# A change to a kernel

A Trainium2 kernel in Tile. Each change is traced through the code before it is run; then its result is given, and at the end why.

## The reference

~~~python
import jax, jax.numpy as jnp
from jax import lax
import numpy as np
D_MODEL = 1024
BATCH = 1
SEQ = 2048
DEPTH = 1
HEAD_DIM = 64
MIX_WIDTH = D_MODEL
FOX_HEADS = (MIX_WIDTH // 2) // HEAD_DIM
SWA_Q_HEADS = (MIX_WIDTH // 2) // HEAD_DIM
SWA_KV_HEADS = 2
SWA_GROUP = SWA_Q_HEADS // SWA_KV_HEADS
WINDOW = 128
Q_BLOCK = 128
ROPE_THETA = 10000.0
RMS_EPS = 1e-6
FOX_W = FOX_HEADS * HEAD_DIM
SWA_W = SWA_Q_HEADS * HEAD_DIM
SWA_KV_W = SWA_KV_HEADS * HEAD_DIM
IN_SIZES = (FOX_W, FOX_W, FOX_W, FOX_HEADS, FOX_W, SWA_W, SWA_KV_W, SWA_KV_W, SWA_W)
IN_WIDTH = FOX_W * 4 + FOX_HEADS + SWA_W * 2 + SWA_KV_W * 2
kernel_name = "hybrid_fox_swa_sink_parallel_heads"
def rms_norm(x, g):
    xf = x.astype(jnp.float32)
    y = xf * lax.rsqrt(jnp.mean(xf * xf, axis=-1, keepdims=True) + RMS_EPS)
    return (y * g.astype(jnp.float32)).astype(x.dtype)
def rope(x, positions):
    half = HEAD_DIM // 2
    inv_freq = ROPE_THETA ** (-jnp.arange(half, dtype=jnp.float32) / half)
    ang = positions.astype(jnp.float32)[..., None] * inv_freq
    cos = jnp.cos(ang)[:, :, None, :]
    sin = jnp.sin(ang)[:, :, None, :]
    xf = x.astype(jnp.float32)
    x1, x2 = xf[..., :half], xf[..., half:]
    return jnp.concatenate([x1 * cos - x2 * sin, x2 * cos + x1 * sin], axis=-1).astype(x.dtype)
def forgetting_attention(q, k, v, f_logit):
    B, S, H, d = q.shape
    nb = S // Q_BLOCK
    cum = jnp.cumsum(jax.nn.log_sigmoid(f_logit.astype(jnp.float32)), axis=1)
    cum = cum.transpose(0, 2, 1)
    kh = k.transpose(0, 2, 1, 3)
    vh = v.transpose(0, 2, 1, 3)
    q_blocks = q.transpose(0, 2, 1, 3).reshape(B, H, nb, Q_BLOCK, d).transpose(2, 0, 1, 3, 4)
    c_blocks = cum.reshape(B, H, nb, Q_BLOCK).transpose(2, 0, 1, 3)
    key_pos = jnp.arange(S)
    scale = d ** -0.5
    def one_block(args):
        qb, cb, n = args
        s = jnp.einsum('bhqd,bhkd->bhqk', qb, kh, preferred_element_type=jnp.float32) * scale
        s = s + cb[..., None] - cum[:, :, None, :]
        q_pos = n * Q_BLOCK + jnp.arange(Q_BLOCK)
        causal = key_pos[None, :] <= q_pos[:, None]
        s = jnp.where(causal, s, -jnp.inf)
        p = jax.nn.softmax(s, axis=-1)
        return jnp.einsum('bhqk,bhkd->bhqd', p.astype(vh.dtype), vh)
    out = lax.map(one_block, (q_blocks, c_blocks, jnp.arange(nb)))
    return out.transpose(1, 0, 3, 2, 4).reshape(B, S, H * d)
def sliding_window_sink_attention(q, k, v, sinks):
    B, S, _, d = q.shape
    nb = S // Q_BLOCK
    qb = q.reshape(B, nb, Q_BLOCK, SWA_KV_HEADS, SWA_GROUP, d)
    def with_prev(t):
        t = t.reshape(B, nb, Q_BLOCK, SWA_KV_HEADS, d)
        prev = jnp.pad(t[:, :-1], ((0, 0), (1, 0), (0, 0), (0, 0), (0, 0)))
        return jnp.concatenate([prev, t], axis=2)
    kk, vv = with_prev(k), with_prev(v)
    s = jnp.einsum('bnqhgd,bnshd->bnhgqs', qb, kk, preferred_element_type=jnp.float32) * (d ** -0.5)
    i = jnp.arange(Q_BLOCK)[:, None]
    j = jnp.arange(2 * Q_BLOCK)[None, :]
    rel = i + Q_BLOCK - j
    band = (rel >= 0) & (rel < WINDOW)
    valid_blk = (jnp.arange(nb)[:, None, None] > 0) | (j[None] >= Q_BLOCK)
    mask = band[None] & valid_blk
    s = jnp.where(mask[None, :, None, None], s, -jnp.inf)
    sink = jnp.broadcast_to(
        sinks.astype(jnp.float32).reshape(SWA_KV_HEADS, SWA_GROUP)[None, None, :, :, None, None],
        s.shape[:-1] + (1,))
    p = jax.nn.softmax(jnp.concatenate([s, sink], axis=-1), axis=-1)[..., :-1]
    out = jnp.einsum('bnhgqs,bnshd->bnqhgd', p.astype(vv.dtype), vv)
    return out.reshape(B, S, SWA_Q_HEADS * d)
def setup_inputs(seed: int = 0) -> dict:
    key = jax.random.key(seed)
    ks = jax.random.split(key, 12)
    x = jax.random.normal(ks[0], (BATCH, SEQ, D_MODEL), jnp.float32)
    c = jax.random.normal(ks[1], (BATCH, D_MODEL), jnp.float32)
    positions = jnp.broadcast_to(jnp.arange(SEQ, dtype=jnp.int32)[None, :], (BATCH, SEQ))
    w_ada = jax.random.normal(ks[2], (DEPTH, D_MODEL, 3 * D_MODEL), jnp.float32) * (0.5 * D_MODEL ** -0.5)
    b_ada = jax.random.normal(ks[3], (DEPTH, 3 * D_MODEL), jnp.float32) * 0.02
    g_pre = 1.0 + 0.1 * jax.random.normal(ks[4], (DEPTH, D_MODEL), jnp.float32)
    w_in = jax.random.normal(ks[5], (DEPTH, D_MODEL, IN_WIDTH), jnp.float32) * D_MODEL ** -0.5
    b_fgate = jax.random.uniform(ks[6], (DEPTH, FOX_HEADS), jnp.float32, 1.0, 4.0)
    sinks = jax.random.normal(ks[7], (DEPTH, SWA_Q_HEADS), jnp.float32)
    w_out = jax.random.normal(ks[8], (DEPTH, MIX_WIDTH, D_MODEL), jnp.float32) * MIX_WIDTH ** -0.5
    g_post = 1.0 + 0.1 * jax.random.normal(ks[9], (DEPTH, D_MODEL), jnp.float32)
    return {"x": x, "c": c, "positions": positions, "w_ada": w_ada, "b_ada": b_ada,
            "g_pre": g_pre, "w_in": w_in, "b_fgate": b_fgate, "sinks": sinks,
            "w_out": w_out, "g_post": g_post}
def reference(x, c, positions, w_ada, b_ada, g_pre, w_in, b_fgate, sinks, w_out, g_post):
    B, S, _ = x.shape
    split_points = [int(v) for v in np.cumsum(IN_SIZES)[:-1]]
    for l in range(DEPTH):
        mod = jax.nn.silu(c) @ w_ada[l] + b_ada[l]
        shift, scale, gate = jnp.split(mod, 3, axis=-1)
        h = rms_norm(x, g_pre[l]) * (1.0 + scale[:, None, :]) + shift[:, None, :]
        proj = h @ w_in[l]
        qa, ka, va, fa, za, qb, kb, vb, zb = jnp.split(proj, split_points, axis=-1)
        oa = forgetting_attention(
            qa.reshape(B, S, FOX_HEADS, HEAD_DIM),
            ka.reshape(B, S, FOX_HEADS, HEAD_DIM),
            va.reshape(B, S, FOX_HEADS, HEAD_DIM),
            fa + b_fgate[l])
        oa = oa * jax.nn.silu(za)
        qb = rope(qb.reshape(B, S, SWA_Q_HEADS, HEAD_DIM), positions)
        kb = rope(kb.reshape(B, S, SWA_KV_HEADS, HEAD_DIM), positions)
        ob = sliding_window_sink_attention(qb, kb, vb.reshape(B, S, SWA_KV_HEADS, HEAD_DIM), sinks[l])
        ob = ob * jax.nn.silu(zb)
        y = jnp.concatenate([oa, ob], axis=-1) @ w_out[l]
        x = x + gate[:, None, :] * rms_norm(y, g_post[l])
    return x
_drawn_inputs = setup_inputs
def setup_inputs(seed=0):
    import zlib
    import numpy as np
    out = dict(_drawn_inputs(seed))
    spreads = {}
    factors = {'sinks': 8.0}
    for name, (base, spread) in spreads.items():
        noise = np.random.default_rng([zlib.crc32(name.encode()), seed]).standard_normal(out[name].shape)
        drawn = base * np.exp(spread * noise) if base else spread * noise
        out[name] = __import__('jax').numpy.asarray(drawn.astype(out[name].dtype))
    for name, factor in factors.items():
        out[name] = (out[name] * factor).astype(out[name].dtype)
    return out
~~~

## The kernel

This version passes the check below. Parts that the changes do not touch are left out, as marked.

~~~python
import math
from contextlib import ExitStack
import concourse.bass as bass
import concourse.tile as tile
from concourse import mybir
from concourse.bass_isa import ReduceOp
from concourse.masks import make_identity
from concourse._compat import with_exitstack
F32 = mybir.dt.float32
F16 = mybir.dt.float16
BF16 = mybir.dt.bfloat16
I16 = mybir.dt.int16
# ... lines 13 to 16 left out
P = 128
S = 2048
D = 1024
KT = D // P
NB = S // P
CH = 512
NCH = S // CH
# ... lines 24 to 32 left out
XM, XR, VW = 66, 69, 129
# ... lines 34 to 54 left out
):
    nc = tc.nc
    V, A, G, PE, SP = nc.vector, nc.scalar, nc.gpsimd, nc.tensor, nc.sync
# ... lines 58 to 60 left out
    PSUM = bass.MemoryType.PSUM
    dram = ctx.enter_context(tc.tile_pool(name="dram", bufs=1, space=DRAM))
    bkx = ExitStack()
    ps_bk = bkx.enter_context(tc.tile_pool(name="ps_bk", bufs=1, space=PSUM, reuse_waits="tile"))
    psx = ExitStack()
    ps_x = psx.enter_context(tc.tile_pool(name="ps_x", bufs=5, space=PSUM, reuse_waits="tile"))
    const = ctx.enter_context(tc.tile_pool(name="const", bufs=1))
    small = ctx.enter_context(tc.tile_pool(name="small", bufs=4))
    o_d = [dram.tile([CH, D], F32, name="o_d0")] + [dram.tile([4, 2, P, D], F16, name=f"o_d{t}") for t in range(1, NCH)]
# ... lines 70 to 118 left out
    def early_pool(name, bufs):
        return early.enter_context(tc.tile_pool(name=name, bufs=bufs, side="right", reuse_waits="tile"))
# ... lines 121 to 124 left out
    hT = [(hpool if i < 2 else hlate).tile([P, 2, KT, CH], F16, name=f"hT{i}") for i in range(NCH)]
# ... lines 126 to 132 left out
    identh = const.tile([P, P], F16, name="identh")
# ... lines 134 to 169 left out
    def after(n, f):
        late.append([n, f])
    def tick():
        now = [f for n, f in late if n <= 1]
        late[:] = [[n - 1, f] for n, f in late if n > 1]
        for f in now:
            f()
# ... lines 177 to 179 left out
    def w_load(key, pieces, eng=None):
        raw = wpool.tile([P, KT, P], F32, tag="wraw", name=f"wr_{key}")
        o = 0
        for col0, n in pieces:
            (eng or G).dma_start(raw[:, :, o:o + n], w_in0[:, col0:col0 + n].rearrange("(k p) n -> p k n", p=P))
            o += n
        wq[key] = [raw]
    def w_load_kv():
# ... lines 188 to 191 left out
        load(G, 0, OFF_KB, 2 * P)
        return lambda: load(SP, 2 * P, OFF_FA, 8)
    def w_max(key):
# ... lines 195 to 198 left out
        G.dma_start(md[:], mx[:])
        wq[key].append(md)
    def w_back(key):
        mxr = mxp.tile([P, P], F32, tag="mxr", name="mxr")
        G.dma_start(mxr[:], wq[key].pop().rearrange("p o -> (p o)").partition_broadcast(P))
# ... lines 204 to 220 left out
    def w_high(key):
# ... lines 222 to 224 left out
        if key[:2] == "va":
            j = int(key[2:])
            if j % 2 == 0:
                wv[j // 2] = fx["wv"].tile([P, 2, KT, 2 * P], F16, tag="whl", name=f"wh_va{j}")
# ... lines 229 to 231 left out
        else:
            whl = pool.tile([P, 2, KT, width], F16, tag="whl", name=f"wh_{key}")
        A.activation(whl[:, 0, :, 0:raw.shape[-1]], raw[:], AF.Identity, scale=sw[:])
        wq[key].append(whl)
    def w_low(key, part, parts=2):
        raw, pw, sw, whl = wq[key]
        ks = slice(KT * part // parts, KT * (part + 1) // parts)
        c_ = slice(0, raw.shape[-1])
        V.scalar_tensor_tensor(whl[:, 1, ks, c_], raw[:, ks], sw[:], whl[:, 0, ks, c_], op0=ALU.mult, op1=ALU.subtract)
        if part == parts - 1:
# ... lines 242 to 247 left out
    def o_store(on, pool, ci, rows_, cols_, eng, lag):
        if ci == 0:
            eng.dma_start(o_d[0][rows_, cols_].rearrange("(u p) c -> p u c", p=P), on)
            return
        u0, u1 = rows_.start // P, rows_.stop // P
        oh = pool.tile([P, u1 - u0, 2, on.shape[-1]], F16, tag="oh", name="oh")
        def low():
            V.tensor_tensor(oh[:, :, 1], on, oh[:, :, 0], op=ALU.subtract)
            eng.dma_start(o_d[ci][u0:u1, :, :, cols_].rearrange("u n p c -> p (u n) c"),
                          oh[:].rearrange("p u n c -> p (u n) c"))
        after(lag, lambda: A.activation(oh[:, :, 0], on, AF.Copy))
        after(lag + 1, low)
# ... lines 260 to 295 left out
    def proj_units(key, ci, evac):
        st_ = {}
        def unit(k):
# ... lines 299 to 301 left out
            for n, (a, b) in enumerate(((0, 0), (0, 1), (1, 0))):
                PE.matmul(ps, whl[:, a, k, :], hT[ci][:, b, k, :],
# ... lines 304 to 307 left out
    def value_units(p, ci, vt):
        st_ = {}
        def unit(n_):
# ... lines 311 to 314 left out
            for k in range(2 * (n_ % 4), 2 * (n_ % 4) + 2):
                for n, (a, b) in enumerate(((0, 0), (1, 0), (0, 1))):
                    PE.matmul(ps[:, (u % 2) * 2 * P:(u % 2 + 1) * 2 * P], hT[ci][:, a, k, u * P:(u + 1) * P],
                              wv[p][:, b, k, :], start=(k == 0 and n == 0), stop=(k == KT - 1 and n == 2))
            if n_ % 8 == 7:
                t0, heads = 4 * ci + 2 * m, slice(4 * p, 4 * p + 4)
                hi, lo = vt[:, t0:t0 + 2, heads, 0:64], vt[:, t0:t0 + 2, heads, 65:VW]
                pv4 = ps.rearrange("p (t h d) -> p t h d", t=2, h=4)
                after(1, lambda: A.activation(hi, pv4, AF.Copy, scale=PS_SCALE))
                def low():
                    for t in range(2):
                        V.scalar_tensor_tensor(lo[:, t], pv4[:, t], PS_SCALE, hi[:, t],
                                               op0=ALU.mult, op1=ALU.subtract)
                    release(st_[m])
                after(2, low)
        return [lambda n=n: unit(n) for n in range(16)]
    def evac_z(kt, key, ci):
        def evac(ps, free):
            t = op_.tile([P, CH], F32, tag="tz", name="tz")
            def mul():
                V.scalar_tensor_tensor(t[:], t[:], 1.0, ps, op0=ALU.add, op1=ALU.mult)
                free()
                G.dma_start(z_d[kt, :, ci * CH:(ci + 1) * CH], t[:])
            after(1, lambda: A.activation(t[:], ps, AF.Tanh, scale=czs[key][:]))
            after(2, mul)
# ... lines 340 to 347 left out
    def squares(ci, us=range(4), eng=None):
        if ci not in rstd:
            rstd[ci] = sm(4, "ss"), sm(4, "rst")
        for u in us:
            junk = hst.tile([P, D], BF16, tag="junk", name="junk", bufs=1)
            x_, sum_ = xt[ci * 4 + u], rstd[ci][0][:, u:u + 1]
            if eng is None:
                A.activation(junk[:], x_, AF.Square, accum_out=sum_)
            else:
                eng.scalar_tensor_tensor(junk[:], x_, 1.0, x_, op0=ALU.mult, op1=ALU.mult, accum_out=sum_)
    def root(ci, us=slice(0, 4)):
        ss, rst = (t[:, us] for t in rstd[ci])
        rv = sm(4, "rs_v")[:, us]
        G.tensor_scalar(rv, ss, 1.0 / D, EPS, op0=ALU.mult, op1=ALU.add)
        G.tensor_tensor(rst, rv, mhalf[:].broadcast_to([P, us.stop - us.start]), op=ALU.pow)
    def normal(ci, us=range(4), eng=None):
        for u in us:
            t, r = ci * 4 + u, rstd[ci][1][:, u:u + 1]
            if eng is A:
                A.activation(xt[t], xt[t], AF.Copy, scale=r)
            else:
                V.tensor_scalar(xt[t], xt[t], r, None, op0=ALU.mult)
    def turn(ci, k, px=None, us=range(4), hi_a=False):
        px = px or ps_x.tile([P, CH], F32, tag="x", name="px")
        def turned_(us):
            for u in us:
                PE.transpose(px[:, u * P:(u + 1) * P], xt[ci * 4 + u][:, k * P:(k + 1) * P], ident[:])
        turned_(us)
        hf = hst.tile([P, CH], F32, tag="hf", name="hf")
        hi, lo = hT[ci][:, 0, k, :], hT[ci][:, 1, k, :]
        def scaled():
            for dst in ([hi] if k % 2 == 0 or hi_a else []) + [hf[:]]:
                A.activation(dst, px[:], AF.Identity, scale=Gp[:, k:k + 1], bias=Shp[:, k:k + 1])
        def split():
            if k % 2 and not hi_a:
                V.tensor_copy(hi, hf[:])
            V.tensor_tensor(lo, hf[:], hi, op=ALU.subtract)
        return scaled, split, turned_
    def turn_x(ci, k):
        scaled, split, _ = turn(ci, k)
        after(1, scaled)
        after(2, split)
# ... lines 390 to 400 left out
    with ExitStack():
# ... lines 402 to 416 left out
        A.dma_start(rows[0:8], g_pre[0].rearrange("(k p) -> k p", p=P))
        A.dma_start(rows[8:32], b_ada[0].rearrange("(k p) -> k p", p=P))
# ... lines 419 to 426 left out
        PE.transpose(bk[0][:, 0:KT + 1], rowc[:], ident[0:KT + 1, 0:KT + 1])
# ... lines 428 to 432 left out
        A.activation(th[:], colc[:, 0:8], AF.Tanh, scale=0.5)
# ... lines 434 to 437 left out
        PE.transpose(bk[2][:, 0:4 * KT], rows[:], ident[0:32, 0:32])
        PE.matmul(bk[1][:], sel[:].rearrange("g a b -> g (a b)"), posf[:], start=True, stop=True)
# ... lines 440 to 443 left out
        def ada_mm(half, lhsT, rows_, begin, end):
            for n in range(2):
                PE.matmul(pm[half][n][:], lhsT, rows_[:, n * CH:(n + 1) * CH], start=begin, stop=end)
# ... lines 447 to 471 left out
        G.affine_select(dm32[:], zero[:], [[-1, P]], ALU.is_ge, NEG, base=0, channel_multiplier=1)
        dm32t = st.tile([P, P], F32, name="dm32t")
        G.affine_select(dm32t[:], zero[:], [[1, P]], ALU.is_ge, NEG, base=0, channel_multiplier=-1)
        G.affine_select(triu[:], ones[:], [[1, P]], ALU.is_ge, 0.0, base=0, channel_multiplier=-1)
        A.activation(dmask[:], dm32[:], AF.Copy)
        A.activation(dmaskT[:], dm32t[:], AF.Copy)
# ... lines 478 to 491 left out
        V.tensor_tensor(kl[:], kl[:], kh[:], op=ALU.subtract)
        rest, parts = TWO_PI, []
        for _ in range(3):
            e = math.floor(math.log2(rest))
            q = 2.0 ** (e - 11)
            part = math.floor(rest / q) * q
            parts.append(part)
            rest -= part
        for kk in (kh, kl):
            V.scalar_tensor_tensor(ang[:], kk[:], -parts[0], ang[:], op0=ALU.mult, op1=ALU.add)
        for kk in (kh, kl):
            G.tensor_scalar(tm[:], kk[:], -parts[1], None, op0=ALU.mult)
            G.tensor_tensor(ang[:], ang[:], tm[:], op=ALU.add)
# ... lines 505 to 507 left out
        PE.transpose(bk[0][0:5, 0:P], mx5[:], ident[:])
# ... lines 509 to 514 left out
        PE.matmul(bk[0][:, P:P + 5], ones[0:5, :], dg5[:], start=True, stop=True)
# ... lines 516 to 552 left out
        normal(0, (0, 1), A)
# ... lines 554 to 564 left out
        A.activation(sp_[:], ang[:], AF.Sin)
        A.activation(sn_[:], sp_[:], AF.Copy, scale=-1.0)
        V.scalar_tensor_tensor(kh[:], ang[:], -1.0, ang[:], op0=ALU.mult, op1=ALU.max)
        V.tensor_scalar(kh[:], kh[:], -1.0, math.pi / 2, op0=ALU.mult, op1=ALU.add)
        A.activation(cs_[:], kh[:], AF.Sin)
        A.activation(th[:], colc[:, 0:8], AF.Tanh, scale=0.5)
# ... lines 571 to 577 left out
        normal(0, (2, 3), A)
# ... lines 579 to 596 left out
        for k in range(KT):
# ... lines 598 to 609 left out
            if k == 4:
                fm = ps_x.tile([P, CH], F32, tag="x", name="fm")
                PE.matmul(fm[:, 0:P], ones[:], dgf, start=True, stop=True)
# ... lines 613 to 630 left out
    def open_fox():
        nonlocal abp
        xlx.close()
        abp = swa_pool("abp", 4)
        early.close()
        fxv = right.enter_context(tc.tile_pool(name="fxv", bufs=1, side="right", reuse_waits="tile"))
        vt = fx["vt"] = fxv.tile([P, NB, 8, VW], F16, name="vt")
        fx["wv"] = right.enter_context(tc.tile_pool(name="wv", bufs=1, side="right", reuse_waits="tile"))
        fx["lk"] = fxv.tile([P, LW], F16, name="lk")
        fx["lq"] = [fxv.tile([P, LW], F16, name=f"lq{n}") for n in range(2)]
        fx["cst"] = cst = fxv.tile([P, XR], F16, name="cst")
        fx["crow"] = fxv.tile([P, P], F16, name="crow")
        for ap, val in ((vt[:, :, :, 64:65], 1.0), (cst[:], 0.0), (fx["lk"][:], 0.0), (fx["lq"][0][:], 0.0),
# ... lines 644 to 646 left out
    def const_turn():
        px = bk[bank()][:]
        PE.matmul(px[0:XR, 0:P], fx["cst"][:], identh[:], start=True, stop=True)
        after(1, lambda: A.activation(fx["crow"][64:XR, :], px[64:XR, 0:P], AF.Copy))
# ... lines 651 to 654 left out
    def va_group(p, ci):
        if (p, ci) not in va_made:
            va_made[p, ci] = value_units(p, ci, fx["vt"])
        return va_made[p, ci]
    swa = ExitStack()
    def swa_pool(name, bufs, **kw):
        return swa.enter_context(tc.tile_pool(name=name, bufs=bufs, reuse_waits="tile", **kw))
    op_ = swa_pool("op", 3)
    onp = swa_pool("onp", 2)
    stp = swa_pool("stp", 2)
    kvp = swa_pool("kvp", 1)
    swt = swa_pool("swt", 1)
    fap = swa_pool("fap", 1)
# ... lines 668 to 670 left out
    kst = [kvp.tile([P, 2, S], F16, name=f"kst{g}") for g in range(2)]
    vb = kvp.tile([P, NB, 2, P], F16, name="vb")
    def evac_rope(ci, finish, pool):
        cols_ = slice(ci * CH, (ci + 1) * CH)
        def evac(ps, free):
# ... lines 676 to 678 left out
            stg = (pool or abp).tile([P, 2, CH], F16, tag="st", name="stb")
            def copy():
                A.activation(qf[:], ps, AF.Copy, scale=PS_SCALE)
# ... lines 682 to 686 left out
            def low():
                V.tensor_tensor(stg[:, 1, :], qc[:], stg[:, 0, :], op=ALU.subtract)
                finish(stg)
            after(1, copy)
            after(2, cos)
# ... lines 692 to 694 left out
            after(7, sine)
            after(8, lambda: A.activation(stg[:, 0, :], qc[:], AF.Copy))
            after(9, low)
# ... lines 698 to 706 left out
    def vb_units(ci):
        st_ = {}
        def unit(n_):
# ... lines 710 to 714 left out
            for k in range(4 * (n_ % 2), 4 * (n_ % 2) + 4):
                for n, (a, b) in enumerate(((0, 0), (1, 0), (0, 1))):
                    PE.matmul(ps, hT[ci][:, a, k, u * P:(u + 1) * P], whl[:, b, k, :],
                              start=(k == 0 and n == 0), stop=(k == KT - 1 and n == 2))
            if n_ % 4 == 3:
                t0, n = 4 * ci + 2 * (u // 2), st_[u // 2]
                ps2 = bk[n][:, 0:2 * VB].rearrange("p (t c) -> p t c", t=2)
                def high():
                    for h in range(2):
                        A.activation(vb[:, t0:t0 + 2, h, 0:64], ps2[:, :, 64 * h:64 * h + 64], AF.Copy, scale=PS_SCALE)
                def low():
                    for h in range(2):
                        V.scalar_tensor_tensor(vb[:, t0:t0 + 2, h, 64:128], ps2[:, :, 64 * h:64 * h + 64], PS_SCALE,
                                               vb[:, t0:t0 + 2, h, 0:64], op0=ALU.mult, op1=ALU.subtract)
# ... lines 729 to 731 left out
                after(1, high)
                after(2, low)
        return [lambda n=n: unit(n) for n in range(8)]
    def gates():
# ... lines 736 to 739 left out
        def logs():
            A.activation(na[:], na[:], AF.Exp)
            A.activation(na[:], na[:], AF.Ln, bias=1.0)
        def total():
            V.scalar_tensor_tensor(nf[:], nf[:], 0.0, na[:], op0=ALU.max, op1=ALU.add)
        def sums():
# ... lines 746 to 748 left out
            PE.matmul(pc[:, 0:P], triu[:], lsf, start=True, stop=True)
            PE.matmul(pc[:, P:2 * P], ones[:], lsf, start=True, stop=True)
# ... lines 751 to 770 left out
        after(1, logs)
        after(3, total)
# ... lines 773 to 778 left out
    class Pair:
        def __init__(self, j, i):
            self.j, self.i, self.g = j, i, j // 2
            self.blocks = [(i + e, max(i + e - 1, 0), 1 + min(i + e, 1)) for e in range(2)]
        def scores(self):
            self.pss = ps_s.tile([P, 2, CH], F32, tag="s", name="pss")
            q = ab[self.j, self.i // 4]
            for e, (i, k0, nk) in enumerate(self.blocks):
                qo, o = (i % 4) * P, e * 2 * P + (2 - nk) * P
                for n, (a, b) in enumerate(((0, 0), (0, 1), (1, 0))):
                    for h in range(2):
                        r = slice(64 * h, 64 * h + 64)
                        PE.matmul(self.pss[:, h, o:o + nk * P], q[r, a, qo:qo + P],
                                  kst[self.g][r, b, k0 * P:(i + 1) * P], start=(n == 0), stop=(n == 2))
        def maxima(self):
            key = f"qb{self.j}"
            s4 = self.pss[:].rearrange("p h (e c) -> p e h c", e=2)
            if self.i == 0:
                V.memset(s4[:, 0, :, 0:P], LOWEST)
            V.copy_predicated(s4[:, :, :, P:2 * P], dmask[:].bitcast(I16).unsqueeze(1).unsqueeze(1).broadcast_to([P, 2, 2, P]),
                              s4[:, :, :, 0:P])
            V.tensor_copy(s4[:, :, :, P - 1:P], snd[key][:].unsqueeze(1).unsqueeze(3).broadcast_to([P, 2, 2, 1]))
            self.s4 = s4[:, :, :, P - 1:2 * P]
            m = sm(4, "b_m")
            V.tensor_reduce(m[:].rearrange("p (e h) -> p e h", e=2), self.s4, axis=AX.X, op=ALU.max)
            self.nb = sm(4, "b_nb")
            V.tensor_scalar(self.nb[:], m[:], nscl[key][:], LIFT, op0=ALU.mult, op1=ALU.add)
        def exps(self):
            key = f"qb{self.j}"
            self.rs = sm(4, "b_rs")
            self.sm_ = sws.tile([P, 4, P + 1], F32, tag="ss", name="sm_")
            for n in range(4):
                A.activation(self.sm_[:, n], self.s4[:, n // 2, n % 2], AF.Exp, scale=scl[key][:],
                             bias=self.nb[:, n:n + 1], accum_out=self.rs[:, n:n + 1])
        def turn(self):
            px = ps_t.tile([P, 4, P], F32, tag="t", name="pxb")
            for n in range(4):
                PE.transpose(px[:, n, :], self.sm_[:, n, 1:P + 1], ident[:])
            even = (8 * self.j + self.i // 2) % 2 == 0
            self.ptt = [ptp.tile([P, 2, 4, P], F16, tag=f"pt{b}", name="ptb") if even else
                        stp.tile([P, 2, CH], F16, tag="st", name="ptb") for b in range(2)]
            ptt = [t[:].rearrange("p a (n c) -> p a n c", n=4) if not even else t[:] for t in self.ptt]
            self.ptt = ptt
            fold = ptp.tile([P, 2, 4, P], F16, tag="fo", name="fold")
            def split():
                A.activation(fold[:, 0], px[:], AF.Copy)
                V.tensor_tensor(fold[:, 1], px[:], fold[:, 0], op=ALU.subtract)
                self.rinv = sm(4, "b_ri")
                V.reciprocal(self.rinv[:], self.rs[:])
                for n in range(2):
                    G.affine_select(ptt[0][:, n], fold[:, n], [[0, 4], [-1, P]], ALU.is_ge, 0.0,
                                    base=-1, channel_multiplier=1)
                    G.affine_select(ptt[1][:, n], fold[:, n], [[0, 4], [1, P]], ALU.is_ge, 0.0,
                                    base=0, channel_multiplier=-1)
            after(1, split)
        def pv(self):
            j, i = self.j, self.i
            po = ps_pv.tile([P, 4, 64], F32, tag="pv", name="pob")
            for e, (i_, k0, nk) in enumerate(self.blocks):
                for h in range(2):
                    for b in range(nk):
                        for n, (pp_, vv) in enumerate(((0, 0), (0, 1), (1, 0))):
                            PE.matmul(po[:, 2 * e + h, :], self.ptt[b + 2 - nk][:, pp_, 2 * e + h, :],
                                      vb[:, k0 + b, self.g, 64 * vv:64 * vv + 64],
                                      start=(b == 0 and n == 0), stop=(b == nk - 1 and n == 2))
            def out_():
                on = onp.tile([P, 2, P], F32, tag="on", name="on")
                V.tensor_tensor(on[:].rearrange("p e (h d) -> p (e h) d", h=2), po[:],
                                self.rinv[:].unsqueeze(2).broadcast_to([P, 4, 64]), op=ALU.mult)
                o_store(on[:], onp, i // 4, slice((i % 4) * P, (i % 4 + 2) * P), slice((4 + j) * P, (5 + j) * P), G, 1)
            after(1, out_)
    pkeys, punits = [], []
    def add(key, us):
        if key in ("va01", "va23"):
            for j in key[2:]:
                add(f"va{j}", [])
        elif key not in pkeys and key not in ("kb", "vb"):
            at = len(punits) - {"za3": 4}.get(key, 20 if key[:2] == "za" else 0)
            for n, (lead, f) in enumerate(((42, lambda: w_load(key, pieces(key))), (31, lambda: w_max(key)),
                                           (21, lambda: w_back(key)), (12, lambda: w_scale(key)),
                                           (9, lambda: w_high(key)), (7, lambda: w_low(key, 0)),
                                           (5, lambda: w_low(key, 1)), (4, lambda: w_done(key)))):
                if n >= 4 and key[:2] in ("qk", "za"):
                    lead -= 1
                if n < 4 and key == "qb0":
                    lead += (16, 14, 12, 4)[n]
                if key[:2] in ("zb", "va"):
                    lead += {"va0": 26, "va2": 26, "zb3": 18}.get(key, 8)
                if n == 0 and key in ("qk1", "za0"):
                    lead += 8
                if key == "zb1":
                    lead = at - (6, 42, 48, 67, 71, 73, 75, 77)[n]
                if key == "zb0":
                    if n >= 3:
                        events.setdefault((11, 11, 13, 14, 15)[n - 3], []).append(f)
                else:
                    events.setdefault(max(at - lead, n), []).append(f)
# ... lines 876 to 880 left out
    for kind, j in (("zb", 0), ("zb", 1), ("zb", 2), ("va", 0), ("zb", 3), ("va", 1)):
# ... lines 882 to 884 left out
        else:
            others += [(key, proj_units(key, ci, evac_z(4 + j, key, ci))) for ci in range(NCH)]
    def at_slice(n, f):
        events.setdefault(n, []).append(f)
    def z_all():
        PE.matmul(bk[2][:, 0:P], ones[:], dgz[:], start=True, stop=True)
# ... lines 891 to 900 left out
    for ci in range(NCH):
# ... lines 902 to 952 left out
    def evac_qk(hd, ci):
        cols_ = slice(ci * CH, (ci + 1) * CH)
        def evac(ps, free):
            T = Ts[hd % 2]
            stg = stp.tile([P, 2, CH], F16, tag="st", name="stq")
            def lo():
                V.scalar_tensor_tensor(stg[:, 1, :], ps, PS_SCALE, stg[:, 0, :], op0=ALU.mult, op1=ALU.subtract)
# ... lines 960 to 964 left out
            after(1, lambda: A.activation(stg[:, 0, :], ps, AF.Copy, scale=PS_SCALE))
            after(2, lo)
# ... lines 967 to 970 left out
        j, ci = hd // 2, 2 * (hd % 2) + n
        return proj_units(f"za{j}", ci, evac_z(j, f"za{j}", ci))
    for ci in range(NCH):
# ... lines 974 to 978 left out
    for hd in range(1, 7):
        for part in range(6):
            if part in (3, 5):
                add(f"za{(hd - 1) // 2}", za_units(hd - 1, (part - 3) // 2))
            else:
                add(f"qk{hd}", qk_units(hd, (0, 1, 2, 0, 3)[part]))
# ... lines 985 to 987 left out
    N_OPEN = len(punits)
    for n in (2, 3):
        add("qk7", qk_units(7, n))
    N_LAST = len(punits)
    for n in range(2):
        add("za3", za_units(7, n))
    windows = [Pair(j, i) for j in range(4) for i in range(0, NB, 2)]
    pos = [0]
    def fill(n, each=None):
        for _ in range(n):
            for f in events.pop(pos[0], []):
                f()
            punits[pos[0]]()
            pos[0] += 1
            if each:
                each()
    cnt = [0]
    def tick2():
        cnt[0] += 1
        if cnt[0] % 2 == 0:
            tick()
    with swa_order:
        fill(N_PRO - 4, tick2)
        psx.close()
        sws = swa_pool("sws", 2)
        ptp = swa_pool("ptp", 1)
        ps_s = swa_pool("ps_s", 1, space=PSUM)
        ps_t = swa_pool("ps_t", 1, space=PSUM)
        ps_pv = swa_pool("ps_pv", 1, space=PSUM)
        wsp = swa_pool("wsp", 2)
        wss, wst = sm(16, "a_m"), sm(2, "wst")
        wsq = {}
        base = N_PRO
        NW = len(windows)
        windows[0].scores()
        windows[0].maxima()
        fill(2, tick2)
        windows[0].exps()
        fill(2, tick2)
        for n, wd in enumerate(windows):
            goal = base + (N_SWA - base) * (n + 1) // NW
            todo = goal - pos[0]
            part = [todo * (m + 1) // 4 - todo * m // 4 for m in range(4)]
            tick()
            if n:
                wd.maxima()
            fill(part[0])
            if n:
                windows[n - 1].turn()
            tick()
            if n:
                wd.exps()
            fill(part[1])
            tick()
            if n > 1:
                windows[n - 2].pv()
            fill(part[2])
            tick()
            fill(part[3])
            if n + 1 < NW:
                windows[n + 1].scores()
            if n:
                A.activation(wsq[n - 1][:], wsq[n - 1][:], AF.Square, accum_out=wss[:, (n - 1) % 16:(n - 1) % 16 + 1])
            if n == 16:
                V.tensor_reduce(wst[:, 0:1], wss[:], axis=AX.X, op=ALU.add)
            wsq[n] = wsp.tile([P, 2 * P], F32, tag="wsq", name="wsq")
            SP.dma_start(wsq[n][:], w_out0[n // 4 * P:(n // 4 + 1) * P, n % 4 * 2 * P:(n % 4 + 1) * 2 * P])
        tick()
        fill(5)
        windows[NW - 1].turn()
        tick()
        fill(5)
        windows[NW - 2].pv()
        tick()
        fill(6)
        windows[NW - 1].pv()
        tick()
        tick()
        A.activation(wsq[NW - 1][:], wsq[NW - 1][:], AF.Square, accum_out=wss[:, 15:16])
        V.tensor_reduce(wst[:, 1:2], wss[:], axis=AX.X, op=ALU.add)
        wsum = sm(1, "w_mx2")
        V.tensor_reduce(wsum[:], wst[:], axis=AX.X, op=ALU.add)
    swa.close()
    swx.close()
    fox = ExitStack()
    def fox_pool(name, bufs, **kw):
        return fox.enter_context(tc.tile_pool(name=name, bufs=bufs, reuse_waits="tile", **kw))
    ps_st = fox_pool("ps_st", 1, space=PSUM)
    ps_po = fox_pool("ps_po", 1, space=PSUM)
    ps_bx = fox_pool("ps_bx", 1, space=PSUM)
    bk += [ps_bx.tile([P, CH], F32, name=f"bk{n}") for n in (3, 4)]
    order_ += [3, 4]
    foxl, foxo = ExitStack(), ExitStack()
    op_ = foxl.enter_context(tc.tile_pool(name="opa", bufs=2, reuse_waits="tile"))
    stp = foxl.enter_context(tc.tile_pool(name="stpa", bufs=3, reuse_waits="tile"))
    fxq = fox_pool("fxq", 1, side="right")
    gat = fox_pool("gat", 1, side="right")
    fxr = fox_pool("fxr", 3, side="right")
    cmask = gat.tile([P, CH], BF16, name="cmask")
    fxs = ExitStack()
    fxp = fxs.enter_context(tc.tile_pool(name="fxp", bufs=3, side="right", reuse_waits="tile"))
    fxh = fxs.enter_context(tc.tile_pool(name="fxh", bufs=3, side="right", reuse_waits="tile"))
    gacc = gat.tile([P, D], F32, name="gacc")
    gw = {}
    def gate_load(k):
        gw[k] = gat.tile([P, D], F32, tag="gw", name=f"gw{k}")
        src = {KT: b_ada[0, 2 * D:3 * D].partition_broadcast(P), KT + 1: g_post[0].partition_broadcast(P)}
        G.dma_start(gw[k][:], src[k] if k in src else w_ada0[k * P:(k + 1) * P, 2 * D:3 * D])
    def gate_use(k):
# ... lines 1097 to 1100 left out
        elif k == KT:
            for n in range(2):
                cc = slice(n * CH, (n + 1) * CH)
                pg = bk[bank()][:]
                PE.matmul(pg, ones[:], gacc[:, cc], start=True, stop=True)
# ... lines 1106 to 1113 left out
    def ext_rows(cols, w, places):
        px = bk[bank()][:]
        PE.matmul(px[0:LW, 0:P], cols, identh[:], start=True, stop=True)
        rw = fxr.tile([48, P], F16, tag="rw", name="rw")
        def put():
            A.activation(rw[0:w, :], px[0:w, 0:P], AF.Copy)
            for c0, n, dst in places:
                SP.dma_start(dst, rw[c0:c0 + n, :])
        after(1, put)
    vt, lk, lq = fx["vt"], fx["lk"], fx["lq"]
    Ts = [fxq.tile([P, 4, S], F16, name=f"T{n}") for n in range(2)]
# ... lines 1125 to 1139 left out
    def max_units(hd, ci):
        T = Ts[hd % 2]
        def seg(u, pc):
# ... lines 1143 to 1148 left out
            PE.matmul(mx[:, :w], T[0:XM, 0, i * P:(i + 1) * P], T[0:XM, 2, pc * CH:pc * CH + w],
                      start=True, stop=True)
            if pc < ci:
                V.tensor_reduce(m3[:, u, pc:pc + 1], mx[:, :w], axis=AX.X, op=ALU.max)
            else:
                V.tensor_tensor_reduce(mx[:, :w], mx[:, :w], cmask[:, CH - w:], scale=1.0, scalar=2 * NEG,
                                       op0=ALU.add, op1=ALU.max, accum_out=m3[:, u, pc:pc + 1])
        def rows():
            m3 = mxt.pop((hd, ci))[:].rearrange("p (u c) -> p u c", u=4)
            if ci:
                m4 = sm(4, "a_m4")
                V.tensor_reduce(m4[:], m3[:, :, 0:ci + 1], axis=AX.X, op=ALU.max)
                m4 = m4[:]
            else:
                m4 = m3[:, :, 0]
            lq_ = lq[ci % 2]
            V.tensor_scalar(lq_[:, 0:4], m4, -1.0 / XA, None, op0=ALU.mult)
            mr = sm(4, "a_mr")
            V.scalar_tensor_tensor(mr[:], lq_[:, 0:4], XA, m4, op0=ALU.mult, op1=ALU.add)
            V.tensor_scalar(lq_[:, 4:8], mr[:], -1.0 / XB, None, op0=ALU.mult)
        def ext():
            ext_rows(lq[ci % 2][:], 8,
                     [(0, 8, T[66:68, 0, ci * CH:(ci + 1) * CH])])
        us = [lambda u=u, pc=pc: seg(u, pc) for u in range(4) for pc in range(ci + 1)]
        us[-1] = lambda f=us[-1]: (f(), rows())
        return us, ext
    class Step:
        def __init__(self, hd, ci, blocks, first, last):
            self.hd, self.ci, self.first, self.last = hd, ci, first, last
            self.blocks, o = [], 0
            for b in blocks:
                u0 = max(0, b - 4 * ci)
                self.blocks.append((b, u0, o))
                o += CH - u0 * P
            self.w = o
        def scores(self):
            T, ci = Ts[self.hd % 2], self.ci
            self.st = ps_st.tile([P, 2 * CH], F32, tag="st", name="sta")
            for b, u0, o in self.blocks:
                w = CH - u0 * P
                kb_ = slice(b * P, (b + 1) * P)
                qc = slice(ci * CH + u0 * P, (ci + 1) * CH)
                diag = b >= 4 * ci
                PE.matmul(self.st[:, o:o + w], T[:, 3, kb_], T[:, 1, qc], start=True, stop=False)
                PE.matmul(self.st[:, o:o + w], T[0:XR, 2, kb_], T[0:XR, 0, qc], start=False, stop=not diag)
                if diag:
                    PE.matmul(self.st[:, o:o + P], identb[:], dmaskT[:], start=False, stop=True)
        def exp32(self):
            self.p32 = fxp.tile([P, 2 * CH], F32, tag="p32", name="p32")
            A.activation(self.p32[:, :self.w], self.st[:, :self.w], AF.Exp, scale=scl[f"qk{self.hd}"][:], bias=lift[:])
        def high(self):
            self.ph = fxh.tile([P, 2, 2 * CH], F16, tag="ph", name="pha")
            A.activation(self.ph[:, 0, :self.w], self.p32[:, :self.w], AF.Copy)
        def low(self):
            V.tensor_tensor(self.ph[:, 1, :self.w], self.p32[:, :self.w], self.ph[:, 0, :self.w], op=ALU.subtract)
        def pv(self):
            hd, ph = self.hd, self.ph
            if self.first:
                self.po_[0] = ps_po.tile([P, 4, 65], F32, tag="po", name="poa")
            po = self.po_[0]
            for n, (b, u0, o) in enumerate(self.blocks):
                for u in range(u0, 4):
                    pq = slice(o + (u - u0) * P, o + (u - u0 + 1) * P)
                    PE.matmul(po[:, u, :], ph[:, 0, pq], vt[:, b, hd, 0:65],
                              start=(self.first and n == 0 and u == 0), stop=False)
                    PE.matmul(po[:, u, 0:64], ph[:, 0, pq], vt[:, b, hd, 65:VW], start=False, stop=False)
                    PE.matmul(po[:, u, :], ph[:, 1, pq], vt[:, b, hd, 0:65], start=False,
                              stop=(self.last and n == len(self.blocks) - 1))
            if self.last:
                rinv = sm(4, "a_ri")
                V.reciprocal(rinv[:], po[:, :, 64])
                on = op_.tile([P, 4, 64], F32, tag="ona", name="ona")
                V.tensor_tensor(on[:], po[:, :, 0:64], rinv[:].unsqueeze(2).broadcast_to([P, 4, 64]), op=ALU.mult)
                if hd == 7 and self.ci == 0:
                    for t in range(2):
                        G.tensor_copy(outs[t].o[:, 7 * 64:8 * 64], on[:, t, :])
                o_store(on[:], op_, self.ci, slice(0, CH), slice(hd * 64, (hd + 1) * 64), SP, 1 if hd == 7 else 2)
        po_ = {}
    steps = []
    for hd in range(8):
        for ci in range(NCH):
            bl = [[b, b + 1] for b in range(0, 4 * ci + 4, 2)]
            steps += [Step(hd, ci, b, n == 0, n == len(bl) - 1) for n, b in enumerate(bl)]
    NS = len(steps) // 8
    munits, ext = [], None
    for hd in range(8):
        for ci in range(NCH):
            us, ext2 = max_units(hd, ci)
            munits += us[:4] + ([ext] if ext else []) + us[4:]
            ext = ext2
    munits += [lambda: None] * 6 + [ext]
    M_HEAD, M_LEAD, PV_LAG = 44, 34, 2
    def w_slot(n):
        return oio["w"][:, n // KT, n % KT, :]
    def open_out():
# ... lines 1244 to 1247 left out
        op_ = foxo.enter_context(tc.tile_pool(name="opo", bufs=2, reuse_waits="tile"))
        stp = Quarters(fx["wv"].tile([P, 2, KT, 2 * P], F16, tag="whl", name="sv"))
        oio["w"] = wo.tile([P, 2, KT, D], F16, name="wohl")
# ... lines 1251 to 1265 left out
    def w_out_split(m):
        k, cc = m % KT, slice((m // KT) * CH, (m // KT + 1) * CH)
        raw, hi = w_raw.pop(m), w_slot(k)[:, cc]
        A.activation(hi, raw[:], AF.Copy, scale=wsc[:, k:k + 1])
        V.scalar_tensor_tensor(w_slot(8 + k)[:, cc], raw[:], wsc[:, k:k + 1], hi, op0=ALU.mult, op1=ALU.subtract)
# ... lines 1271 to 1274 left out
        def tile(self, shape, dtype, **kw):
            v = self.flat[:, self.n * HALF:(self.n + 1) * HALF]
            self.n = (self.n + 1) % 4
            if dtype == F32:
                return v.bitcast(F32)
            if dtype == BF16:
                v = v.bitcast(BF16)
            return v.rearrange("p (a b) -> p a b", a=shape[1])
    class Out:
# ... lines 1284 to 1307 left out
        def turn(self, lag, sq=2):
            if self.t < 4:
                px = [bk[bank()][:].rearrange("p (k n) -> p k n", k=4) for _ in range(2)]
                for k in range(KT):
                    PE.transpose(px[k // 4][:, k % 4, :], self.o[:, k * P:(k + 1) * P], ident[:])
            self.hl = wpool.tile([P, 2, KT, P], F16, tag=("whl", "wraw")[self.t % 2], name="oz")
            self.sc = sm(1, "w_pw")
            hi, lo = self.hl[:, 0], self.hl[:, 1]
            gs = sm(1, "w_mx")
            gs1 = gs[:].bitcast(BF16)[:, 1:2]
            def gate():
                if self.t < 4:
                    for h in range(2):
                        z = self.z[:, 4 * h:4 * h + 4, :]
                        V.tensor_tensor(z, px[h], z, op=ALU.mult)
# ... lines 1323 to 1326 left out
            def squares_():
                junk = stp.tile([P, KT, P], BF16, tag="st", name="zj")
                A.activation(junk[:], self.z, AF.Square, accum_out=gs[:])
            def scale_():
                pg = bk[bank()][:, 0:1]
                PE.matmul(pg, ones[:].bitcast(BF16).rearrange("p (n two) -> p two n", two=2)[:, 1], gs1,
# ... lines 1333 to 1337 left out
            after(1, gate)
            after(sq, squares_)
            after(lag, scale_)
            after(lag + 1, lambda: A.activation(hi, self.z, AF.Copy, scale=self.sc[:]))
            after(lag + 2, lambda: V.scalar_tensor_tensor(lo, self.z, self.sc[:], hi, op0=ALU.mult, op1=ALU.subtract))
        def last(self, k):
# ... lines 1344 to 1352 left out
            for k2 in range(2 * (k % 4), 2 * (k % 4) + 2):
                for m_, (i, j) in enumerate(((0, 0), (0, 1), (1, 0))):
                    PE.matmul(py, self.hl[:, i, k2, :], w_slot(8 * j + k2)[:, cc],
# ... lines 1356 to 1358 left out
            def evac():
                junk = stp.tile([P, 2, CH], BF16, tag="st", name="yj")
                A.activation(junk[:, 0, 0:w], py, AF.Square, scale=self.inv[:], accum_out=self.ss[:, 1 + h:2 + h])
                if h == 0:
                    self.more = sm(4, "a_ri")[:, 0:1]
                    G.tensor_scalar(self.more, self.ss[:, 0:1], self.ss[:, 1:2], D * EPS, op0=ALU.add, op1=ALU.add)
                else:
                    self.rst = sm(1, "y_rs")
                    V.tensor_tensor(self.more, self.ss[:, 2:3], self.more, op=ALU.add)
                    G.tensor_tensor(self.rst[:], self.more, mhalf[:], op=ALU.pow)
# ... lines 1369 to 1372 left out
            after(1, evac)
        def product(self, n, k):
            if n == 1 and self.t == NB - 1:
                return self.last(k)
# ... lines 1377 to 1385 left out
            for m_, (i, j) in enumerate(((0, 0), (0, 1), (1, 0))):
                PE.matmul(py, self.hl[:, i, k, :], w_slot(8 * j + k)[:, cc],
# ... lines 1388 to 1390 left out
            def evac():
# ... lines 1392 to 1395 left out
                def square():
                    A.activation(junk[:, 0, :], py, AF.Square, scale=self.inv[:], accum_out=self.ss[:, n:n + 1])
                    release(b)
                after(1, square)
            after(1, evac)
            if n == 1:
                after(4, self.root)
                after(7, self.store)
        def root(self):
            ss = self.ss
            more = sm(4, "a_ri")[:, 0:1]
            G.tensor_scalar(more, ss[:, 0:1], ss[:, 1:2], D * EPS, op0=ALU.add, op1=ALU.add)
            self.rst = sm(1, "y_rs")
            G.tensor_tensor(self.rst[:], more, mhalf[:], op=ALU.pow)
# ... lines 1410 to 1417 left out
    for t, n in [(0, 0), (1, 0), (0, 1), (1, 1)] + [(t, n) for t in range(2, NB) for n in range(2)]:
        start_.setdefault(t, len(ounits))
        for q in range(KT):
            ounits.append(lambda t=t, n=n, q=q: outs[t].product(n, q))
# ... lines 1422 to 1439 left out
    with tc.manual_schedule():
# ... lines 1441 to 1444 left out
        const_rows(1, A)
        key_limbs(0)
        fill(4, tick)
        pw_ = bk[bank()][:, 0:1]
        PE.matmul(pw_, ones[:], wsum[:], start=True, stop=True)
        root_scale(wrt[:], pw_)
        limbs1, ahead = False, 0
        while pos[0] < N_V3 or mi < M_LEAD:
            fill(1)
            if mi >= M_LEAD - 20 and mi % 2:
                fill(1)
# ... lines 1456 to 1464 left out
            tick()
        for _ in range(3):
            tick()
        key_rows(1)
        steps[0].scores()
# ... lines 1470 to 1474 left out
        for s, stp_ in enumerate(steps):
# ... lines 1476 to 1481 left out
            fil = fill
# ... lines 1483 to 1506 left out
            tick()
# ... lines 1508 to 1514 left out
            if s + 1 < len(steps):
                steps[s + 1].scores()
            tick()
            for m in w_at.get(s + (3 if hd < 7 else 2), []):
                w_out_load(m)
            if s >= PV_LAG:
                steps[s - PV_LAG].pv()
# ... lines 1522 to 1525 left out
            if not opened and pos[0] >= N_OPEN and (r >= 14 or not late):
                while late:
                    tick()
# ... lines 1529 to 1548 left out
        tick()
        for n in range(PV_LAG, 0, -1):
            steps[-n].pv()
        tick()
        tick()
# ... lines 1554 to 1557 left out
        for _ in range(4):
            tick()
# ... lines 1560 to 1566 left out
def kernel(**inputs):
# ... lines 1568 to 1581 left out
    for i, (shape, dtype) in enumerate(_OUTS):
        dt = _mybir.dt.from_np(_np.dtype(dtype))
        args.append(nc.dram_tensor(f"out_{i}_dram", shape, dt, kind="ExternalOutput").ap())
# ... lines 1585 to 1588 left out
~~~

## The check

Each version is built for the chip and then run in the instruction-level simulator with its race detector on. The run must end, and the outputs must be finite and agree with the reference within bounds. A version can fail by a data race, a semaphore race, a deadlock, NaN or inf, wrong values, a read of memory that it has not written, or a refusal by the build. The simulator fills memory that was never written with NaN and refuses most reads of bytes that still belong to an earlier tile. Tile gives a tile its slot at its first write; tiles of one tag take their slots in the order in which the code first writes them, while other ready work may be reordered; a deadlock over slots is found when the kernel is built. The race detector takes semaphore waits and drains, with what follows from them, as order. Queue order serves between TensorE's matmuls and transposes, except in the row-tile case below; on another engine it does not order a compute instruction's write after an earlier compute instruction's read, whatever the distance. It also counts as data races, when nothing orders them, two engines on one PSUM bank and 32-partition quadrant, reads included; two matmuls from different row tiles of one tiling mode into one bank and quadrant; and two Pool instructions in which different Q7 cores both read or both write the same 16 partitions, the cores being counted from each operand's start partition. A wait on an engine's compute instruction covers its earlier compute instructions. Most reads of SBUF or PSUM bytes last written under another tensor's name are refused, padding included.

## Change 1, to the kernel above

~~~diff
--- before.py
+++ after.py
@@ -1175,6 +1175,7 @@
     class Step:
         def __init__(self, hd, ci, blocks, first, last):
             self.hd, self.ci, self.first, self.last = hd, ci, first, last
+            self.product = hd == 7 and ci == NCH - 1 and last
             self.blocks, o = [], 0
             for b in blocks:
                 u0 = max(0, b - 4 * ci)
@@ -1188,7 +1189,7 @@
                 w = CH - u0 * P
                 kb_ = slice(b * P, (b + 1) * P)
                 qc = slice(ci * CH + u0 * P, (ci + 1) * CH)
-                diag = b >= 4 * ci
+                diag = self.product
                 PE.matmul(self.st[:, o:o + w], T[:, 3, kb_], T[:, 1, qc], start=True, stop=False)
                 PE.matmul(self.st[:, o:o + w], T[0:XR, 2, kb_], T[0:XR, 0, qc], start=False, stop=not diag)
                 if diag:
@@ -1197,10 +1198,16 @@
             self.p32 = fxp.tile([P, 2 * CH], F32, tag="p32", name="p32")
             A.activation(self.p32[:, :self.w], self.st[:, :self.w], AF.Exp, scale=scl[f"qk{self.hd}"][:], bias=lift[:])
         def high(self):
-            self.ph = fxh.tile([P, 2, 2 * CH], F16, tag="ph", name="pha")
-            A.activation(self.ph[:, 0, :self.w], self.p32[:, :self.w], AF.Copy)
+            ph = fxh.tile([P, 4 * CH], F16, tag="ph", name="pha")
+            lo = 2 * self.blocks[1][2]
+            self.ph = ph[:, 0:lo], ph[:, lo:2 * lo]
+            self.four = ph[:, 0:2 * lo].rearrange("p (n c) -> p n c", n=4)[:, :, 0:P]
+            A.activation(self.ph[0][:, :self.w], self.p32[:, :self.w], AF.Copy)
         def low(self):
-            V.tensor_tensor(self.ph[:, 1, :self.w], self.p32[:, :self.w], self.ph[:, 0, :self.w], op=ALU.subtract)
+            hi, lo = (p_[:, :self.w] for p_ in self.ph)
+            V.tensor_tensor(lo, self.p32[:, :self.w], hi, op=ALU.subtract)
+            if self.blocks[0][0] >= 4 * self.ci and not self.product:
+                G.affine_select(self.four, self.four, [[0, 4], [1, P]], ALU.is_ge, 0.0, base=0, channel_multiplier=-1)
         def pv(self):
             hd, ph = self.hd, self.ph
             if self.first:
@@ -1209,10 +1216,10 @@
             for n, (b, u0, o) in enumerate(self.blocks):
                 for u in range(u0, 4):
                     pq = slice(o + (u - u0) * P, o + (u - u0 + 1) * P)
-                    PE.matmul(po[:, u, :], ph[:, 0, pq], vt[:, b, hd, 0:65],
+                    PE.matmul(po[:, u, :], ph[0][:, pq], vt[:, b, hd, 0:65],
                               start=(self.first and n == 0 and u == 0), stop=False)
-                    PE.matmul(po[:, u, 0:64], ph[:, 0, pq], vt[:, b, hd, 65:VW], start=False, stop=False)
-                    PE.matmul(po[:, u, :], ph[:, 1, pq], vt[:, b, hd, 0:65], start=False,
+                    PE.matmul(po[:, u, 0:64], ph[0][:, pq], vt[:, b, hd, 65:VW], start=False, stop=False)
+                    PE.matmul(po[:, u, :], ph[1][:, pq], vt[:, b, hd, 0:65], start=False,
                               stop=(self.last and n == len(self.blocks) - 1))
             if self.last:
                 rinv = sm(4, "a_ri")
~~~

### Trace

1. The diff, hunk by hunk.
 - `Step.__init__`: adds the boolean `self.product`, true only for hd 7, ci 3, last step.
 - `scores`: `diag = self.product`. The third matmul, `identb` by `dmaskT` into `self.st[:, o:o + P]` (PSUM tile "st" of `ps_st`), now runs only in that step. The `stop` flag follows.
 - `high`: the tag "ph" tile of `fxh` goes from [P, 2, 2*CH] to [P, 4*CH] F16. `self.ph` becomes two views, and `self.four` is a [P, 4, P] view.
 - `low`: same subtract on the new views, then an added in-place `G.affine_select` on `self.four` in diagonal steps.
 - `pv`: operands become `ph[0][:, pq]` and `ph[1][:, pq]`.

2. Shapes and offsets. `bl` always has two blocks, so `self.blocks[1]` exists.
 - Off-diagonal step (ci=1, blocks 0,1): u0=0,0, o=0,512, w=1024, `lo`=1024. High is columns 0..1023, low is 1024..2047.
 - First diagonal step (blocks 4ci, 4ci+1): u0=0,1, o=0,512, w=896, `lo`=1024.
 - Second (4ci+2, 4ci+3): u0=2,3, o=0,256, w=256+128=384, `lo`=512.
 The limit 2*lo is at most 2048 = 4*CH, and w never exceeds `lo`. The tile has the same 4096 bytes per partition and the same tag and `bufs=3`, so neither space nor slots change.

3. Does `four` hit the diagonal squares? With `lo`=1024, n=4 gives a pitch of 512: columns 0, 512, 1024, 1536, which are high of block 0, high of block 1 (o=512), low of block 0 and low of block 1. With `lo`=512 the pitch is 256: columns 0, 256, 512, 768, again o=0 and o=256 in each half. The square starts at o because `qc` starts at `ci * CH + u0 * P` = b*P. All four squares are hit.

4. Are those bytes written first? In the second diagonal step high writes 0..383 and low writes 512..895; `four` reads 0..127, 256..383, 512..639, 768..895. In the first step high writes 0..895 and low 1024..1919; `four` reads up to 1663. Every byte was written under tile "pha" just before. The `pv` slices end at o + (4-u0)*P, at most w. No unwritten read.

5. Is the sense of the mask right? `self.st` has keys on partitions (`T[:, 3, kb_]` is stationary) and queries on columns. Pattern [1, P] with `channel_multiplier=-1`, `base=0` and `is_ge` keeps query - key >= 0. This is the form that builds `dm32t`, and 0.0 is the right fill after the exponential. The last step (blocks 14, 15, both diagonal) keeps the matmul mask and skips the select. No diagonal block is left unmasked, and none is masked wrongly.

6. PSUM flags: outside the product step the second matmul has `stop=not diag`, hence True. Each block still begins with `start=True`. The blocks' columns o=0 and 512 lie in different banks; the second diagonal step has o=0 and 256 in one bank, one group finishing before the next starts. The bits are sound.

7. Ordering of the new Pool instruction. It reads what ScalarE (high) and VectorE (low) wrote and overwrites it; VectorE's read of `hi` precedes the overwrite of `hi`. Tile tracks RAW, WAR and WAW on the tile and emits the semaphores. `low` must already come before `pv` in the code, since `pv` reads the low half, so the matmuls wait on Pool. Both operands are SBUF F16 starting at partition 0, so each Q7 core touches its own 16 partitions, as the Trainium skill page on GPSIMD describes. In place, each element maps to itself. No race appears here. The call sites of `low` are left out.

8. What values does the select now discard? Before, `dmaskT` added NEG to future keys before `AF.Exp`. Now the exponential sees raw future scores. Their bound is the question: the row maxima come from `max_units`, where the diagonal segment adds `cmask` before the max, so the maximum subtracted through `lq` covers causal keys alone. A future score is not bounded by it.

9. How large is a future score? The reference adds `cb - cum`, and `cum` is a running sum of log_sigmoid, hence decreasing. For key > query, the term c_q - c_k is positive and grows by softplus(-f) per position. `b_fgate` is uniform in 1..4 and f has a spread of about 1.1 around it. A head with bias near 1.3 gains about 0.3 to 0.4 per position; across 127 positions that is about 40 to 50. Even a head at 2.5 gains roughly 0.12 per position, about 15. The causal maximum of the row is at least its own diagonal score, where the forget term is 0, and the q·k term has a spread near 1.2. So the exponent at a square's corner reaches tens.

10. What follows in the formats? In `exp32`, exp(45) is about 3.5e19, finite in F32. In `high`, `A.activation(self.ph[0][:, :self.w], self.p32[:, :self.w], AF.Copy)` writes F16, whose largest finite value is 65504, about exp(11.1). The value of `lift` is left out, but it cannot rescue this: causal values need to live in F16 with their maximum at exp(`lift`), so `lift` near -30 would destroy them. The F16 write is therefore inf in many places from the first diagonal step (hd 0, ci 0) of a low-bias head. Then `low` reads inf and forms finite - inf = -inf.

11. Does the select hide it? `affine_select` chooses 0.0 instead of multiplying, so the later matmuls would receive zeros and the output could be finite and correct. All overflow lies strictly in the future triangle, as kept keys are bounded by the row maximum. But infinity has already been produced and then read, by VectorE and by Pool. The check counts NaN or inf, and the printed code elsewhere stays finite (NEG, LOWEST, and the fold in `Pair`, which is bounded). Whether the F16 write saturates, the Trainium skill does not say.

12. Weighing. Layout, mask sense, initialisation, flags and ordering all close. The remaining fault is the unmasked exponential, whose F16 copy overflows whatever the schedule, at the first diagonal steps. If non-finite intermediates are checked, the run stops there; if only outputs are, the select clears them and the version passes. The forecast is inf on the way, with a pass as the main alternative.

Verdict before the run: it produces NaN or inf (chance of passing: 36 in 100).

### Result

The version produced NaN or inf.

~~~text
NonfiniteError: pha_7483 has 7281 nonfinite elements, 6.348528180803571%
~~~

## Trying a fix

Step 10 found this fault: `pha_7483` is the F16 tile written in `high`, and 7281 at 6.3485 % implies 114688 elements, 128 by 896, a first diagonal step's high half. Future keys must become zero in F32 `p32`, before `high` narrows them.

~~~diff
--- before.py
+++ after.py
@@ -1198,15 +1198,15 @@
             self.p32 = fxp.tile([P, 2 * CH], F32, tag="p32", name="p32")
             A.activation(self.p32[:, :self.w], self.st[:, :self.w], AF.Exp, scale=scl[f"qk{self.hd}"][:], bias=lift[:])
+            if self.blocks[0][0] >= 4 * self.ci and not self.product:
+                two = self.p32[:, 0:2 * self.blocks[1][2]].rearrange("p (n c) -> p n c", n=2)[:, :, 0:P]
+                G.affine_select(two, two, [[0, 2], [1, P]], ALU.is_ge, 0.0, base=0, channel_multiplier=-1)
         def high(self):
             ph = fxh.tile([P, 4 * CH], F16, tag="ph", name="pha")
             lo = 2 * self.blocks[1][2]
             self.ph = ph[:, 0:lo], ph[:, lo:2 * lo]
-            self.four = ph[:, 0:2 * lo].rearrange("p (n c) -> p n c", n=4)[:, :, 0:P]
             A.activation(self.ph[0][:, :self.w], self.p32[:, :self.w], AF.Copy)
         def low(self):
             hi, lo = (p_[:, :self.w] for p_ in self.ph)
             V.tensor_tensor(lo, self.p32[:, :self.w], hi, op=ALU.subtract)
-            if self.blocks[0][0] >= 4 * self.ci and not self.product:
-                G.affine_select(self.four, self.four, [[0, 4], [1, P]], ALU.is_ge, 0.0, base=0, channel_multiplier=-1)
         def pv(self):
             hd, ph = self.hd, self.ph
~~~

The select now clears both diagonal squares in `p32`, at pitch 512 or 256, so `high` and `low` see only causal values and zeros. Tile orders ScalarE, Pool and ScalarE on that tile, and no slot or byte is added. The risk is the F32 exponential itself: an exponent above about 88 in a head with a low forget bias would make `p32` infinite. The estimate of tens in step 9 leaves room. Chance of passing: 83 in 100.

The patched version passed the check.

The run confirms that zeroing the squares in `p32` before `high` removes the overflow, and that the F32 exponentials stayed finite for these inputs; larger forget terms are not covered, and the patched version was not run on a chip. It cures the fault and keeps the mask matmuls skipped. It gives up the four-square F16 select, and `high` now waits for Pool in those steps. Capping the scores before `AF.Exp` would be another place; that was not tried.

## Why change 1 failed

The rule comes from the check, as its message shows: a non-finite value in an intermediate tile can fail the run when a compute instruction such as the subtract in `low` reads it, even if a later instruction would discard it. Before the change `diag = b >= 4 * ci` added `dmaskT` in every diagonal step, so `AF.Exp` saw only scores that the subtracted maximum bounds, or masked ones, and the F16 copy saw only their exponentials.

On a chip the select would put 0.0 over just these future entries, so the result may be right. That was not run.

The trace in hindsight. Steps 8 to 10 decided it, and the width counted in step 2 places the message at a first diagonal step. Step 8 rested on `cmask`, whose fill is left out, step 10 on the unseen value of `lift` and on a guess at the head, and step 7 on the unseen call site of `low`. The result settles the doubt left in steps 11 and 12: an inf in an intermediate that `low` reads stops the run although `affine_select` would overwrite it later. It does not settle whether the failing version's final output would have been right. The pass of the patched version bears out step 10's choice of the F16 copy: for these inputs the unmasked exponential fits F32, as its estimate had it.

To carry over. When a causal mask moves from before the exponential to after it, bound the unmasked scores against the row maximum actually subtracted and against the narrowest dtype written before the select.
